# A change to a kernel

A Trainium2 kernel in Tile. Each change is traced through the code before it is run; then its result is given, and at the end why.

## The inputs

From the reference program:

~~~python
D_MODEL = 1024
BATCH = 1
SEQ = 256
DEPTH = 1
ATT_HEAD_DIM = 128
ATT_HEADS = 8
ATT_WIDTH = ATT_HEADS * ATT_HEAD_DIM
MOBA_BLOCK = 256
MOBA_TOPK = 3
MOBA_QCHUNK = 64
REL_BUCKETS = 32
REL_MAX_DIST = 2048
MLSTM_HEADS = 4
MLSTM_WIDTH = D_MODEL
MLSTM_HEAD_DIM = MLSTM_WIDTH // MLSTM_HEADS
MLSTM_CHUNK = 64
QKV_BLOCK = 4
CONV_WIDTH = 4
MIX_WIDTH = ATT_WIDTH + MLSTM_WIDTH
IN_COLS = 4 * ATT_WIDTH + 2 * MLSTM_WIDTH
RMS_EPS = 1e-6
LN_EPS = 1e-5
kernel_name = "hymba_moba_mlstm_sandwich"
_first_inputs = setup_inputs
_narrow_inputs = setup_inputs
~~~

The reference program's inputs, by name, type and shape:

~~~text
x: float32 [1, 256, 1024]
rel_bias: float32 [32, 8]
g_pre: float32 [1, 1024]
g_post: float32 [1, 1024]
w_in: float32 [1, 1024, 6144]
conv_w: float32 [1, 4, 1024]
conv_b: float32 [1, 1024]
wq_m: float32 [1, 256, 4, 4]
wk_m: float32 [1, 256, 4, 4]
wv_m: float32 [1, 256, 4, 4]
w_if: float32 [1, 3072, 8]
b_if: float32 [1, 8]
mh_norm: float32 [1, 1024]
skip: float32 [1, 1024]
w_out: float32 [1, 2048, 1024]
~~~

## The kernel

This version passes the check below.

~~~python
import math
from contextlib import ExitStack
import numpy as np
import concourse.bass as bass
import concourse.tile as tile
from concourse import mybir
from concourse._compat import with_exitstack
F32 = mybir.dt.float32
F32R = mybir.dt.float32r
AF = mybir.ActivationFunctionType
OP = mybir.AluOpType
PSUM = bass.MemoryType.PSUM
DRAM = bass.MemoryType.DRAM
P = 128
D = 1024
S = 256
KT = D // P
AH = 8
MH = 4
EH = 256
ROW = 6 * D
NEG = -1.0e30
REL_BUCKETS = 32
REL_MAX_DIST = 2048
RMS_EPS = 1e-6
LN_EPS = 1e-5
WAKE = 5
WAKE2 = 3
VWAIT = 1
GATES = 6
HEADS = 13
HSTEP = 2
ASTEP = 3
def dram(ap, offset, dims):
    return bass.AP(tensor=ap.tensor, offset=ap.offset + offset, ap=[list(d) for d in dims])
@with_exitstack
def hybrid_layer(ctx, tc, x, rel_bias, g_pre, g_post, w_in, conv_w, conv_b, wq_m, wk_m, wv_m,
                 w_if, b_if, mh_norm, skip, w_out, onehot, out):
    nc = tc.nc
    pe, act, dve, pool = nc.tensor, nc.scalar, nc.vector, nc.gpsimd
    cst = ctx.enter_context(tc.tile_pool(name="cst", bufs=1))
    wts = ctx.enter_context(tc.tile_pool(name="wts", bufs=3))
    wrk = ctx.enter_context(tc.tile_pool(name="wrk", bufs=2))
    psm = ctx.enter_context(tc.tile_pool(name="psm", bufs=8, space=PSUM))
    drm = ctx.enter_context(tc.tile_pool(name="drm", bufs=1, space=DRAM))
    ctx.enter_context(tc.manual_schedule())
    def bank(name):
        return psm.tile([P, 512], F32, tag="bank", name=name)
    def raw_tile(name):
        return wts.tile([P, 2048], F32, tag="raw", name=name, bufs=4)
    def half_kb(name, n):
        return wrk.tile([P, n], F32, tag="kb2", name=name, bufs=6)
    chunks = [("m", c, 4 * D + 256 * c) for c in range(4)]
    chunks += [("g", c, 3 * D + 256 * c) for c in range(4)]
    for pr in range(4):
        if pr == 3:
            chunks += [("z", c, 5 * D + 256 * c) for c in range(4)]
        chunks += [(kind, pr, base + 256 * pr) for kind, base in (("q", 0), ("k", D), ("v", 2 * D))]
    NIN = len(chunks)
    NALL = NIN + 8
    raws, his, los = {}, {}, {}
    def load(n, parts=1, only=None):
        if n >= NALL:
            return
        if n not in raws:
            raws[n] = raw_tile("raw%d" % n)
        r = raws[n]
        if n < NIN:
            r = r.rearrange("p (k c) -> p k c", c=256)
            w = KT // parts
            for i in only or range(parts):
                nc.sync.dma_start(r[:, i * w:(i + 1) * w, :],
                                  dram(w_in, i * w * P * ROW + chunks[n][2],
                                       [[ROW, P], [P * ROW, w], [1, 256]]))
        else:
            nc.sync.dma_start(r.rearrange("p (k c) -> p k c", c=D),
                              dram(w_out, order[n - NIN] * P * D, [[D, P], [P * D, 2], [1, D]]))
    def split_hi(n, i, parts=2):
        if n >= NALL:
            return
        if i == 0:
            his[n] = wts.tile([P, 2048], F32R, tag="hi", name="hi%d" % n)
        w = 2048 // parts
        sl = slice(i * w, (i + 1) * w)
        act.copy(his[n][:, sl], raws[n][:, sl])
    def split_lo(n, i, parts=2):
        if n >= NALL or n < 0:
            return
        if i == 0:
            los[n] = wts.tile([P, 2048], F32R, tag="lo", name="lo%d" % n)
        w = 2048 // parts
        sl = slice(i * w, (i + 1) * w)
        dve.tensor_tensor(los[n][:, sl], raws[n][:, sl], his[n][:, sl].bitcast(F32), OP.subtract)
    order = [8, 10, 12, 14, 0, 2, 4, 6]
    big = ctx.enter_context(tc.tile_pool(name="big", bufs=1))
    vecs = cst.tile([64, P], F32, name="vecs")
    xin = raw_tile("xin").rearrange("p (t d) -> p t d", d=D)
    nc.gpsimd.dma_start(vecs[0:8, :], dram(g_pre, 0, [[P, 8], [1, P]]))
    def load_x(c):
        for t in range(2):
            nc.sync.dma_start(xin[:, t, c * 512:(c + 1) * 512],
                              dram(x, t * P * D + c * 512, [[D, P], [1, 512]]))
    load_x(0)
    load(0, parts=4, only=(0, 1))
    load_x(1)
    load(0, parts=4, only=(2, 3))
    load(1, parts=2)
    ones = cst.tile([P, 256], F32, name="ones")
    dve.memset(ones, 1.0)
    ident = cst.tile([P, P], F32, name="ident")
    pool.affine_select(ident, ones[:, 0:P], pattern=[[1, P]], compare_op=OP.is_equal, fill=0.0,
                       base=0, channel_multiplier=-1)
    nhalf = cst.tile([P, 2], F32, name="nhalf")
    pool.memset(nhalf, -0.5)
    wake = wrk.tile([P, 2], F32, name="wake")
    act.activation(wake, ones[:, 0:2], AF.Silu)
    def stay_awake(n):
        wk = bank("wake")
        for _ in range(n):
            pe.matmul(wk[:, 0:P], ones[:, 0:P], ones[:, 0:P], start=True, stop=True)
    stay_awake(WAKE)
    cols = cst.tile([P, 64], F32, name="cols")
    hhi = cst.tile([P, KT, S], F32R, name="hhi")
    hlo = cst.tile([P, KT, S], F32R, name="hlo")
    xc = big.tile([P, KT, S], F32, name="xc")
    hp = {}
    def turn(k0):
        for k in range(k0, k0 + 4):
            hp[k] = bank("hp")
        for t in range(2):
            for k in range(k0, k0 + 4):
                pe.transpose(hp[k][:, t * P:(t + 1) * P], xin[:, t, k * P:(k + 1) * P], ident)
        if k0 == 0:
            vp = bank("vp")
            pe.transpose(vp[:, 0:8], vecs[0:8, :], ident[0:8, 0:8])
            dve.tensor_copy(cols[:, 0:8], vp[:, 0:8])
        for k in range(k0, k0 + 4):
            act.activation(hhi[:, k, :], hp[k][:, 0:S], AF.Copy, scale=cols[:, k:k + 1])
            dve.scalar_tensor_tensor(hlo[:, k, :], hp[k][:, 0:S], cols[:, k:k + 1],
                                     hhi[:, k, :].bitcast(F32), op0=OP.mult, op1=OP.subtract)
            if k % 2 == 1:
                split_hi(0, k // 2, parts=4)
                split_lo(0, k // 2, parts=4)
    rcol = cst.tile([P, 2], F32, name="rcol")
    rbc = cst.tile([P, S], F32, name="rbc")
    def rms_sums():
        junk = xc.rearrange("p a b -> p (a b)")
        ss = wrk.tile([P, 2], F32, name="ss")
        act.activation(junk[:, 0:D], xin[:, 0, :], AF.Square, accum_out=ss[:, 0:1])
        dve.scalar_tensor_tensor(junk[:, D:], xin[:, 1, :], 1.0, xin[:, 1, :], op0=OP.mult,
                                 op1=OP.mult, accum_out=ss[:, 1:2])
        return ss
    def rms_root(ss):
        dve.tensor_scalar(ss, ss, 1.0 / D, RMS_EPS, op0=OP.mult, op1=OP.add)
        pool.tensor_tensor(rcol, ss, nhalf, OP.pow)
    def rms_diag():
        dg = half_kb("dg", S)
        for t in range(2):
            dve.tensor_scalar(dg[:, t * P:(t + 1) * P], ident, rcol[:, t:t + 1], None, op0=OP.mult)
        return dg
    def rms_spread(dg):
        rp = bank("rp")
        pe.matmul(rp[:, 0:S], ones[:, 0:P], dg, start=True, stop=True)
        dve.tensor_copy(rbc, rp[:, 0:S])
    wgt = cst.tile([P, 16, 32], F32, name="wgt")
    sel = cst.tile([P, 8], F32, name="sel")
    bif = cst.tile([MH, 2], F32, name="bif")
    bd = big.tile([P, 16, P], F32R, tag="ym0", name="bd").bitcast(F32)
    bda, bdv = bd[:, 0:8, :], bd[:, 8:16, :]
    bias = cst.tile([P, AH, S], F32, name="bias")
    xm = big.tile([P, KT, S + 3], F32, tag="xm", name="xm")
    qp = big.tile([P, KT, S], F32, name="qp")
    v1 = big.tile([P, 2, MH, EH + 1], F32, tag="v1", name="v1")
    tmp = big.tile([P, KT, S], F32, tag="ym1", name="tmp").rearrange("p a b -> p (a b)")
    wb = cst.tile([P, 3, 8, 4], F32, name="wb")
    wk32 = tmp[0:32, 0:128].rearrange("p (t n) -> p t n", n=16)
    wif32 = tmp[0:32, 128:896].rearrange("p (t n) -> p t n", n=32)
    relm = cst.tile([REL_BUCKETS + 1, AH], F32, name="relm")
    oneh = tmp[0:REL_BUCKETS + 1, 896:1280]
    blk = cst.tile([P, 32], F32, name="blk")
    blt = cst.tile([32, P], F32, name="blt")
    def setup_early():
        pool.affine_select(blk, ones[:, 0:32], pattern=[[-4, 32]], compare_op=OP.is_ge, fill=0.0,
                           base=0, channel_multiplier=1)
        pool.affine_select(blk, blk, pattern=[[4, 32]], compare_op=OP.is_ge, fill=0.0,
                           base=3, channel_multiplier=-1)
        pool.affine_select(blt, ones[0:32, 0:P], pattern=[[1, P]], compare_op=OP.is_ge, fill=0.0,
                           base=0, channel_multiplier=-4)
        pool.affine_select(blt, blt, pattern=[[-1, P]], compare_op=OP.is_ge, fill=0.0,
                           base=3, channel_multiplier=4)
        pool.memset(xm[:, :, 0:3], 0.0)
        pool.memset(v1[:, :, :, EH:EH + 1], 1.0)
        pool.memset(relm[REL_BUCKETS:REL_BUCKETS + 1, :], NEG)
    for o, v, n in ((8, conv_w, 32), (40, conv_b, 8), (48, mh_norm, 8), (56, skip, 8)):
        nc.sync.dma_start(vecs[o:o + n, :], dram(v, 0, [[P, n], [1, P]]))
    for i, w in enumerate((wq_m, wk_m, wv_m)):
        nc.sync.dma_start(wb[:, i], dram(w, 0, [[4, P], [512, 8], [1, 4]]))
    nc.sync.dma_start(wk32, dram(wk_m, 0, [[16, 32], [512, 8], [1, 16]]))
    load(2)
    nc.sync.dma_start(wif32, dram(w_if, 0, [[32, 32], [1024, 24], [1, 32]]))
    nc.sync.dma_start(bif, dram(b_if, 0, [[1, MH], [MH, 2]]))
    nc.sync.dma_start(relm[0:REL_BUCKETS, :], rel_bias)
    nc.sync.dma_start(oneh, onehot)
    def setup():
        pool.memset(wgt, 0.0)
        yield 1
        vp2 = bank("vp2")
        pe.transpose(vp2[:, 0:64], vecs, ident[0:64, 0:64])
        dve.tensor_copy(cols[:, 8:64], vp2[:, 8:64])
        dve.tensor_reduce(sel, ident.rearrange("p (j g) -> p g j", g=32)[:, 0:8, :],
                          axis=mybir.AxisListType.X, op=OP.add)
        yield 1
        kr = bank("kr")
        pe.matmul(kr[:, 0:128], blt, wk32.rearrange("p t n -> p (t n)"), start=True, stop=True)
        qk = half_kb("qk", 128).rearrange("p (t j o) -> p t j o", j=4, o=4)
        dve.tensor_tensor(qk, wb[:, 0].unsqueeze(2).to_broadcast([P, 8, 4, 4]),
                          kr[:, 0:128].rearrange("p (t j o) -> p t j o", j=4, o=4), OP.mult)
        aqk = cst.tile([P, 8, 4], F32, name="aqk")
        dve.tensor_reduce(aqk, qk, axis=mybir.AxisListType.X, op=OP.add)
        dve.tensor_scalar(aqk, aqk, EH ** -0.5, None, op0=OP.mult)
        for t in range(8):
            for dst, src in ((bda, aqk), (bdv, wb[:, 2])):
                pool.tensor_tensor(dst[:, t, :].rearrange("p (m j) -> p m j", j=4),
                                   src[:, t, :].unsqueeze(1).to_broadcast([P, 32, 4]),
                                   blk.unsqueeze(2).to_broadcast([P, 32, 4]), OP.mult)
        yield 1
        weff = tmp[:, 1664:1856].rearrange("p (i t g) -> p i t g", i=3, g=8)
        for i in range(3):
            wr = bank("wr")
            pe.matmul(wr[:, 0:256], blt, wif32[:, 8 * i:8 * i + 8, :].rearrange("p t n -> p (t n)"),
                      start=True, stop=True)
            wf = half_kb("wf", 256).rearrange("p (t g o) -> p t g o", g=8, o=4)
            dve.tensor_tensor(wf, wb[:, i].unsqueeze(2).to_broadcast([P, 8, 8, 4]),
                              wr[:, 0:256].rearrange("p (t o g) -> p t g o", g=8, o=4), OP.mult)
            dve.tensor_reduce(weff[:, i], wf, axis=mybir.AxisListType.X, op=OP.add)
            if i < 2:
                yield 1
        dve.tensor_tensor(wgt[:, 0:8, 0:8], weff[:, 0], weff[:, 1], OP.add)
        dve.tensor_copy(wgt[:, 8:16, 0:8], weff[:, 2])
        yield 1
        bp = bank("bp")
        pe.matmul(bp[0:AH, 0:384], relm, oneh, start=True, stop=True)
        brow = tmp[0:AH, 1280:1664]
        dve.tensor_copy(brow, bp[0:AH, 0:384])
        bdr = drm.tile([AH, 384], F32, name="bdr")
        nc.gpsimd.dma_start(bdr, brow)
        btp = drm.tile([AH, P, S], F32, name="btp")
        nc.gpsimd.dma_start(btp, dram(bdr, P - 1, [[384, AH], [-1, P], [1, S]]))
        nc.gpsimd.dma_start(bias, btp.rearrange("h p k -> p h k"))
    side = []
    def spawn(gen, at):
        side.append([at, gen])
    def run_side(slot):
        for item in list(side):
            if item[0] <= slot:
                wait = next(item[1], None)
                if wait is None:
                    side.remove(item)
                else:
                    item[0] = slot + wait
    ymh = yml = None
    dl = cst.tile([P, MH, 384], F32, name="dl")
    gc = cst.tile([P, 4, MH], F32, name="gc")
    u = qp
    def conv(c, ps):
        dve.tensor_tensor(xm[:, 2 * c:2 * c + 2, 3:], ps, rb2, OP.mult)
        yield 1
        cv = half_kb("cv", 512).rearrange("p (i n) -> p i n", n=S)
        for i in range(2):
            f = 2 * c + i
            act.activation(cv[:, i], xm[:, f, 0:S], AF.Copy, scale=cols[:, 8 + f:9 + f])
        yield 1
        for i in range(2):
            f = 2 * c + i
            for j in range(1, 4):
                dve.scalar_tensor_tensor(cv[:, i], xm[:, f, j:j + S],
                                         cols[:, 8 + 8 * j + f:9 + 8 * j + f], cv[:, i],
                                         op0=OP.mult, op1=OP.add)
            yield 1
            act.activation(xc[:, f, :], cv[:, i], AF.Silu, bias=cols[:, 40 + f:41 + f])
        yield VWAIT
        vps = bank("vps").rearrange("p (t n) -> p t n", n=EH)
        for t in range(2):
            for i in range(2):
                f = 2 * c + i
                pe.matmul(vps[:, t, i * P:(i + 1) * P], xm[:, f, 3 + t * P:3 + (t + 1) * P],
                          bdv[:, f, :], start=True, stop=True)
        dve.tensor_copy(v1[:, :, c, 0:EH], vps)
        yield 1
        qps = bank("qps").rearrange("p (a n) -> p a n", n=S)
        for i in range(2):
            pe.matmul(qps[:, i, :], bda[:, 2 * c + i, :], xc[:, 2 * c + i, :], start=True, stop=True)
        act.copy(qp[:, 2 * c:2 * c + 2, :], qps)
    def row(name):
        return cst.tile([MH, S], F32, name=name)
    def gates():
        gp = bank("gp")
        for n in range(16):
            g = n % 4
            rhs = xc[:, n, :] if n < 8 else xm[:, n - 8, 3:]
            pe.matmul(gp[32 * g:32 * g + 32, 0:S], wgt[:, n, :], rhs, start=n < 4, stop=n >= 12,
                      tile_position=(0, 32 * g))
        gsb = half_kb("gsb", S)
        act.copy(gsb, gp[:, 0:S])
        yield 1
        gif = bank("gif").rearrange("p (a n) -> p a n", n=S)
        for a in range(2):
            pe.matmul(gif[0:MH, a, :], sel[:, 4 * a:4 * a + 4], gsb, start=True, stop=True)
        fb, lf, fc, ar, mx, nm, gd = [row(n) for n in ("fb", "lf", "fc", "ar", "mx", "nm", "gd")]
        dve.tensor_scalar(fb, gif[0:MH, 1, :], bif[:, 1:2], None, op0=OP.add)
        dve.scalar_tensor_tensor(lf, fb, -1.0, fb, op0=OP.mult, op1=OP.min)
        yield 1
        act.activation(lf, lf, AF.Exp)
        act.activation(lf, lf, AF.Ln, bias=1.0)
        yield 1
        dve.scalar_tensor_tensor(lf, fb, 0.0, lf, op0=OP.min, op1=OP.subtract)
        dve.tensor_tensor_scan(fc, ones[0:MH, :], lf, 0.0, OP.mult, OP.add)
        dve.scalar_tensor_tensor(ar, gif[0:MH, 0, :], bif[:, 0:1], fc, op0=OP.add, op1=OP.subtract)
        dve.tensor_tensor_scan(mx, ones[0:MH, :], ar, 0.0, OP.mult, OP.max)
        dve.tensor_scalar(nm, mx, -1.0, None, op0=OP.mult)
        dve.tensor_tensor(fb, fc, mx, OP.add)
        yield 1
        act.activation(gd, fb, AF.Exp, scale=-1.0)
        mdr = drm.tile([MH, S], F32, name="mdr")
        nc.gpsimd.dma_start(mdr, nm)
        nc.gpsimd.dma_start(dl[:, :, 0:S], dram(mdr, 0, [[0, P], [S, MH], [1, S]]))
        nc.gpsimd.dma_start(dl[:, :, S:], dram(mdr, P, [[0, P], [S, MH], [1, P]]))
        for o in (0, S):
            pool.affine_select(dl[:, :, o:o + P], dl[:, :, o:o + P], pattern=[[0, MH], [1, P]],
                               compare_op=OP.is_ge, fill=NEG, base=0, channel_multiplier=-1)
        yield 1
        cp = bank("cp")
        for i, (src, t) in enumerate(((ar, 0), (ar, 1), (gd, 0), (gd, 1))):
            pe.transpose(cp[:, 4 * i:4 * i + 4], src[:, t * P:(t + 1) * P], ident[0:MH, 0:MH])
        dve.tensor_copy(gc, cp[:, 0:16].rearrange("p (a h) -> p a h", h=MH))
    def mlstm_head(h):
        act.activation(dl[:, h, 0:S], dl[:, h, 0:S], AF.Exp, bias=gc[:, 0, h:h + 1])
        act.activation(dl[:, h, S:], dl[:, h, S:], AF.Exp, bias=gc[:, 1, h:h + 1])
        yield 1
        sp = bank("sp")
        for i in range(2):
            f = 2 * h + i
            pe.matmul(sp[:, 0:S], xc[:, f, 0:P], qp[:, f, :], start=i == 0, stop=i == 1)
        for i in range(2):
            f = 2 * h + i
            pe.matmul(sp[:, S:384], xc[:, f, P:], qp[:, f, P:], start=i == 0, stop=i == 1)
        g = half_kb("gmat", 384)
        dve.tensor_tensor(g, sp[:, 0:384], dl[:, h, :], OP.mult)
        yield 1
        st = wrk.tile([P, 2, 6], F32, name="st")
        mv = wrk.tile([P, 2, 2], F32, name="mv")
        den = wrk.tile([P, 2], F32, name="den")
        nps = []
        for t in range(2):
            n = bank("nps")
            pe.matmul(n[:, 0:EH + 1], g[:, t * P:(t + 1) * P], v1[:, 0, h, :], start=True, stop=t == 0)
            if t:
                pe.matmul(n[:, 0:EH + 1], g[:, S:], v1[:, 1, h, :], start=False, stop=True)
            nps.append(n)
        for t in range(2):
            dve.bn_stats(st[:, t, :], nps[t][:, 0:EH])
            dve.tensor_copy(den[:, t:t + 1], nps[t][:, EH:EH + 1])
            dve.bn_aggr(mv[:, t, :], st[:, t, :])
        al = wrk.tile([P, 2], F32, name="al")
        dve.scalar_tensor_tensor(al, den, -1.0, gc[:, 2:4, h], op0=OP.mult, op1=OP.max)
        dve.tensor_tensor(al, al, den, OP.max)
        dve.scalar_tensor_tensor(al, al, LN_EPS, al, op0=OP.mult, op1=OP.mult)
        dve.tensor_tensor(al, al, mv[:, :, 1], OP.add)
        pool.tensor_tensor(al, al, nhalf, OP.pow)
        be = wrk.tile([P, 2], F32, name="be")
        dve.scalar_tensor_tensor(be, mv[:, :, 0], -1.0, al, op0=OP.mult, op1=OP.mult)
        yield 1
        hn = wrk.tile([P, 2, EH], F32, name="hn")
        for t in range(2):
            act.activation(hn[:, t, :], nps[t][:, 0:EH], AF.Identity, bias=be[:, t:t + 1],
                           scale=al[:, t:t + 1])
        for e in range(2):
            f = 2 * h + e
            pool.tensor_scalar(u[:, f, :], xc[:, f, :], cols[:, 56 + f:57 + f], None, op0=OP.mult)
        yield 1
        ht = bank("ht").rearrange("p (e n) -> p e n", n=S)
        for e in range(2):
            for t in range(2):
                pe.transpose(ht[:, e, t * P:(t + 1) * P], hn[:, t, e * P:(e + 1) * P], ident)
        for e in range(2):
            f = 2 * h + e
            dve.scalar_tensor_tensor(u[:, f, :], ht[:, e, :], cols[:, 48 + f:49 + f], u[:, f, :],
                                     op0=OP.mult, op1=OP.add)
    gs, yah = {}, {}
    yal = cst.tile([P, 8, S], F32R, name="yal")
    ym = {}
    gq = {}
    rb2 = rbc.unsqueeze(1).to_broadcast([P, 2, S])
    def attend(h):
        qt, kt, vn = [gq[h // 2][:, i] for i in range(3)]
        i = h % 2
        sp = bank("as")
        pe.matmul(sp[:, 0:S], qt[:, i, P:], kt[:, i, :], start=True, stop=True)
        pe.matmul(sp[:, S:384], qt[:, i, 0:P], kt[:, i, 0:P], start=True, stop=True)
        e = half_kb("ae", 384)
        mn = wrk.tile([P, 2], F32, name="amn")
        rs = wrk.tile([P, 2], F32, name="ars")
        parts = ((0, 0, S), (1, S, 384))
        for a, o, z in parts:
            dve.tensor_tensor_reduce(e[:, o:z], sp[:, o:z], bias[:, h, S - (z - o):], -1.0, 3.0e38,
                                     OP.add, OP.min, mn[:, a:a + 1])
        yield 1
        for a, o, z in parts:
            act.activation(e[:, o:z], e[:, o:z], AF.Exp, scale=-1.0, bias=mn[:, a:a + 1],
                           accum_out=rs[:, a:a + 1])
        yield 1
        dve.reciprocal(rs, rs)
        for a, o, z in parts:
            dve.tensor_scalar(e[:, o:z], e[:, o:z], rs[:, a:a + 1], None, op0=OP.mult)
        yield 1
        tp = bank("atp")
        for n, o in enumerate((S, 0, P)):
            pe.transpose(tp[:, n * P:(n + 1) * P], e[:, o:o + P], ident)
        pt = half_kb("apt", 384)
        act.copy(pt, tp[:, 0:384])
        yield 1
        op = bank("ao")
        pe.matmul(op[:, 0:S], vn[:, 0, i * P:(i + 1) * P], pt[:, 0:S], start=True, stop=False)
        pe.matmul(op[:, P:S], vn[:, 1, i * P:(i + 1) * P], pt[:, S:], start=False, stop=True)
        y = half_kb("ay", S)
        dve.tensor_tensor(y, op[:, 0:S], gs[h], OP.mult)
        yield 1
        yah[h] = big.tile([P, S], F32R, tag="ya%d" % h, name="yah")
        act.copy(yah[h], y)
        yield 1
        dve.tensor_tensor(yal[:, h, :], y, yah[h].bitcast(F32), OP.subtract)
    def gate_a(c, ps):
        g = half_kb("g", 512).rearrange("p (a n) -> p a n", n=S)
        dve.tensor_tensor(g, ps, rb2, OP.mult)
        yield 1
        for i in range(2):
            h = 2 * c + i
            gs[h] = big.tile([P, S], F32, tag="ya%d" % h, name="gs")
            act.activation(gs[h], g[:, i], AF.Silu)
    def gate_z(c, ps):
        if c == 0:
            ym["h"] = big.tile([P, 8, S], F32R, tag="ym1", name="ymh")
            ym["l"] = big.tile([P, 8, S], F32R, tag="ym0", name="yml")
        z = half_kb("zs", 512).rearrange("p (a n) -> p a n", n=S)
        dve.tensor_tensor(z, ps, rb2, OP.mult)
        yield 1
        act.activation(z, z, AF.Silu)
        f = slice(2 * c, 2 * c + 2)
        yield 1
        dve.tensor_tensor(z, z, u[:, f, :], OP.mult)
        yield 1
        act.copy(ym["h"][:, f, :], z)
        yield 1
        dve.tensor_tensor(ym["l"][:, f, :], z, ym["h"][:, f, :].bitcast(F32), OP.subtract)
    def evacuate(n, ps, slot):
        kind, c, _ = chunks[n]
        if kind == "m":
            spawn(conv(c, ps), slot)
            if c == 3:
                spawn(gates(), slot + GATES)
                for h in range(MH):
                    spawn(mlstm_head(h), slot + HEADS + HSTEP * h)
        elif kind == "z":
            spawn(gate_z(c, ps), slot)
        else:
            if kind == "g":
                spawn(gate_a(c, ps), slot)
            elif kind == "q":
                gq[c] = big.tile([P, 3, 2, S], F32, tag=("ym1", "xm", "v1", "xm")[c], name="qkv")
                dve.scalar_tensor_tensor(gq[c][:, 0], ps, P ** -0.5, rb2, op0=OP.mult, op1=OP.mult)
            elif kind == "k":
                dve.tensor_tensor(gq[c][:, 1], ps, rb2, OP.mult)
            else:
                for t in range(2):
                    act.activation(gq[c][:, 2, t], ps[:, t], AF.Copy, scale=rcol[:, t:t + 1])
                spawn(attend(2 * c), slot + 1)
                spawn(attend(2 * c + 1), slot + ASTEP)
    def project(ps, n, m, ks, first, last):
        hi = his[n].rearrange("p (k c) -> p k c", c=256)
        lo = los[n].rearrange("p (k c) -> p k c", c=256)
        pairs = ((hi, hhi), (hi, hlo), (lo, hhi))
        for j in ks:
            wt, ht = pairs[j]
            for k in range(KT):
                a, b = wt[:, k, m * P:(m + 1) * P], ht[:, k, :]
                if chunks[n][0] == "v":
                    a, b = ht[:, k, m * P:(m + 1) * P], wt[:, k, :]
                pe.matmul(ps[:, m, :], a, b, start=first and j == ks[0] and k == 0,
                          stop=last and j == ks[-1] and k == KT - 1, skip_group_check=n == 0)
    def project_first(ps, k0, j):
        hi = his[0].rearrange("p (k c) -> p k c", c=256)
        lo = los[0].rearrange("p (k c) -> p k c", c=256)
        wt, ht = ((hi, hhi), (hi, hlo), (lo, hhi))[j]
        for k in range(k0, k0 + 4):
            for i in range(2):
                pe.matmul(ps[:, i, :], wt[:, k, i * P:(i + 1) * P], ht[:, k, :],
                          start=k == 0 and i == 0 and j == 0, stop=k == 7 and i == 1 and j == 2,
                          skip_group_check=True)
    def split_next(n, m):
        split_hi(n + 2, m)
        if m == 0:
            if n > 0:
                split_lo(n + 1, 1)
        else:
            split_lo(n + 2, 0)
        if m == 0 and n > 0:
            load(n + 3)
    turn(0)
    stay_awake(WAKE2)
    turn(4)
    setup_early()
    slot = 0
    done = None
    for n in range(NIN):
        ps = bank("proj").rearrange("p (m n) -> p m n", n=S)
        for m in range(2):
            if n == 1 and m == 1:
                rms_spread(dg)
            if done is not None and (n, m) != (1, 0):
                evacuate(*done, slot)
                done = None
            run_side(slot)
            if n == 0:
                if m == 0:
                    for j in range(3):
                        project_first(ps, 0, j)
                    split_hi(1, 0)
                    split_hi(1, 1)
                    ss0 = rms_sums()
                    split_lo(1, 0)
                    rms_root(ss0)
                    split_lo(1, 1)
                    dg = rms_diag()
                    spawn(setup(), 1)
                    load(3)
                else:
                    for j in range(3):
                        project_first(ps, 4, j)
            else:
                project(ps, n, m, (0, 1, 2), True, True)
            split_next(n, m)
            slot += 1
        done = (n, ps)
    pieces = ((0, 0, 512), (0, 512, 512), (1, 0, 512), (1, 512, 256), (1, 768, 256))
    acc = []
    def multiply_out(j, p):
        n = NIN + j
        t, c, w = pieces[p]
        for i in range(2):
            f = (order[j] + i) % 8
            yh, yl = (yah[f], yal[:, f]) if order[j] < 8 else (ym["h"][:, f], ym["l"][:, f])
            for q, (yt, wt) in enumerate(((yh, his[n]), (yl, his[n]), (yh, los[n]))):
                pe.matmul(acc[p][:, 0:w], yt[:, t * P:(t + 1) * P], wt[:, i * D + c:i * D + c + w],
                          start=j == 0 and i == 0 and q == 0, stop=j == 7 and i == 1 and q == 2)
    steps = [(((j,), (0, 1)), ((j,), (2, 3, 4))) for j in range(6)]
    steps += [(((6,), (0, 1)), ((7,), (0, 1))), (((6, 7), (2,)), ((6, 7), (3, 4)))]
    xr = go = None
    def finish(p, first, last):
        t, c, w = pieces[p]
        a = acc[p][:, 0:w]
        sq = half_kb("sq", 512)
        act.activation(sq[:, 0:w], a, AF.Square, accum_out=ss[t][:, p:p + 1])
        if first:
            dve.tensor_scalar(ms[t], ss[t][:, p:p + 1], 1.0 / D, RMS_EPS, op0=OP.mult, op1=OP.add)
        else:
            dve.tensor_scalar(ms[t], ss[t][:, p:p + 1], 1.0 / D, ms[t], op0=OP.mult, op1=OP.add)
        dve.tensor_tensor(ob[:, t, c:c + w], a, go[:, c:c + w], OP.mult)
        if last:
            pool.tensor_tensor(ms[t], ms[t], nhalf[:, 0:1], OP.pow)
    def store(t, c, w, queue):
        o = ob[:, t, c:c + w]
        dve.scalar_tensor_tensor(o, o, ms[t], xr[:, t, c:c + w], op0=OP.mult, op1=OP.add)
        queue.dma_start(dram(out, t * P * D + c, [[D, P], [1, w]]), o)
    ss = [wrk.tile([P, 8], F32, name="oss") for _ in range(2)]
    ms = [wrk.tile([P, 1], F32, name="oms") for _ in range(2)]
    for j in range(8):
        for m in range(2):
            if done is not None:
                evacuate(*done, slot)
                done = None
            run_side(slot)
            if not acc:
                acc = [bank("acc%d" % p) for p in range(5)]
            js, ps = steps[j][m]
            for p in ps:
                for jj in js:
                    multiply_out(jj, p)
                if j == 7 and m == 0:
                    finish(0, True, False)
                    finish(1, False, True)
                    store(0, 0, 512, nc.sync)
                    store(0, 512, 512, nc.sync)
                elif j == 7:
                    finish(p - 1, p == 3, False)
            split_next(NIN + j, m)
            slot += 1
        if j == 3:
            xr = raw_tile("xr").rearrange("p (t d) -> p t d", d=D)
            nc.sync.dma_start(xr, dram(x, 0, [[D, P], [P * D, 2], [1, D]]))
            go = raw_tile("go")
            nc.sync.dma_start(go[:, 0:D], dram(g_post, 0, [[0, P], [1, D]]))
            ob = raw_tile("ob").rearrange("p (t d) -> p t d", d=D)
    assert not side
    finish(4, False, True)
    store(1, 0, 384, nc.sync)
    store(1, 384, 384, nc.scalar)
    store(1, 768, 256, nc.sync)
_INS = ["x", "rel_bias", "g_pre", "g_post", "w_in", "conv_w", "conv_b", "wq_m", "wk_m", "wv_m",
        "w_if", "b_if", "mh_norm", "skip", "w_out"]
_OUT = ((1, S, D), "float32")
def _distance_onehot():
    hot = np.zeros((REL_BUCKETS + 1, 384), np.float32)
    half = REL_BUCKETS // 2
    for j in range(384):
        n = 255 - j
        if n < 0:
            b = REL_BUCKETS
        elif n < half:
            b = n
        else:
            b = half + int(math.log(n / half) / math.log(REL_MAX_DIST / half) * (REL_BUCKETS - half))
            b = min(b, REL_BUCKETS - 1)
        hot[b, j] = 1.0
    return hot
def kernel(**inputs):
    import concourse.bacc as _bacc
    import concourse.tile as _tile
    from concourse.bass_utils import run_bass_kernel_spmd as _run
    nc = _bacc.Bacc("TRN2", target_bir_lowering=False, num_devices=1)
    arrays, args = {}, []
    for name in _INS:
        a = np.ascontiguousarray(inputs[name])
        arrays["in_%s_dram" % name] = a
        args.append(nc.dram_tensor("in_%s_dram" % name, a.shape, mybir.dt.from_np(a.dtype),
                                   kind="ExternalInput").ap())
    hot = _distance_onehot()
    arrays["in_onehot_dram"] = hot
    args.append(nc.dram_tensor("in_onehot_dram", hot.shape, F32, kind="ExternalInput").ap())
    args.append(nc.dram_tensor("out_0_dram", _OUT[0], F32, kind="ExternalOutput").ap())
    with _tile.TileContext(nc) as tc:
        hybrid_layer(tc, *args)
    r = _run(nc, [arrays], core_ids=[0])
    return r.results[0]["out_0_dram"]
~~~

## The check

Each version is built for the chip and then run in the instruction-level simulator with its race detector on. The run must end, and the outputs must be finite and agree with the reference within bounds. A version can fail by a data race, a semaphore race, a deadlock, NaN or inf, wrong values, a read of memory that it has not written, or a refusal by the build. The simulator fills memory that was never written with NaN and refuses most reads of bytes that still belong to an earlier tile. Tile gives a tile its slot at its first write; tiles of one tag take their slots in the order in which the code first writes them, while other ready work may be reordered; a deadlock over slots is found when the kernel is built.

## Change 1, to the kernel above

~~~diff
--- before.py
+++ after.py
@@ -27,8 +27,9 @@
 WAKE = 5
 WAKE2 = 3
 VWAIT = 1
-GATES = 6
-HEADS = 13
+CONV = (1, 2, 3, 4)
+GATES = 9
+HEADS = 17
 HSTEP = 2
 ASTEP = 3
 def dram(ap, offset, dims):
@@ -59,16 +60,14 @@
     NIN = len(chunks)
     NALL = NIN + 8
     raws, his, los = {}, {}, {}
-    def load(n, parts=1, only=None):
+    def load(n, parts=1):
         if n >= NALL:
             return
-        if n not in raws:
-            raws[n] = raw_tile("raw%d" % n)
-        r = raws[n]
+        r = raws[n] = raw_tile("raw%d" % n)
         if n < NIN:
             r = r.rearrange("p (k c) -> p k c", c=256)
             w = KT // parts
-            for i in only or range(parts):
+            for i in range(parts):
                 nc.sync.dma_start(r[:, i * w:(i + 1) * w, :],
                                   dram(w_in, i * w * P * ROW + chunks[n][2],
                                        [[ROW, P], [P * ROW, w], [1, 256]]))
@@ -95,15 +94,14 @@
     big = ctx.enter_context(tc.tile_pool(name="big", bufs=1))
     vecs = cst.tile([64, P], F32, name="vecs")
     xin = raw_tile("xin").rearrange("p (t d) -> p t d", d=D)
-    nc.gpsimd.dma_start(vecs[0:8, :], dram(g_pre, 0, [[P, 8], [1, P]]))
+    nc.scalar.dma_start(vecs[0:8, :], dram(g_pre, 0, [[P, 8], [1, P]]))
     def load_x(c):
         for t in range(2):
             nc.sync.dma_start(xin[:, t, c * 512:(c + 1) * 512],
                               dram(x, t * P * D + c * 512, [[D, P], [1, 512]]))
     load_x(0)
-    load(0, parts=4, only=(0, 1))
     load_x(1)
-    load(0, parts=4, only=(2, 3))
+    load(0, parts=4)
     load(1, parts=2)
     ones = cst.tile([P, 256], F32, name="ones")
     dve.memset(ones, 1.0)
@@ -128,12 +126,12 @@
         for k in range(k0, k0 + 4):
             hp[k] = bank("hp")
         for t in range(2):
+            if k0 == 0 and t == 1:
+                vp = bank("vp")
+                pe.transpose(vp[:, 0:8], vecs[0:8, :], ident[0:8, 0:8])
+                dve.tensor_copy(cols[:, 0:8], vp[:, 0:8])
             for k in range(k0, k0 + 4):
                 pe.transpose(hp[k][:, t * P:(t + 1) * P], xin[:, t, k * P:(k + 1) * P], ident)
-        if k0 == 0:
-            vp = bank("vp")
-            pe.transpose(vp[:, 0:8], vecs[0:8, :], ident[0:8, 0:8])
-            dve.tensor_copy(cols[:, 0:8], vp[:, 0:8])
         for k in range(k0, k0 + 4):
             act.activation(hhi[:, k, :], hp[k][:, 0:S], AF.Copy, scale=cols[:, k:k + 1])
             dve.scalar_tensor_tensor(hlo[:, k, :], hp[k][:, 0:S], cols[:, k:k + 1],
@@ -146,9 +144,9 @@
     def rms_sums():
         junk = xc.rearrange("p a b -> p (a b)")
         ss = wrk.tile([P, 2], F32, name="ss")
-        act.activation(junk[:, 0:D], xin[:, 0, :], AF.Square, accum_out=ss[:, 0:1])
-        dve.scalar_tensor_tensor(junk[:, D:], xin[:, 1, :], 1.0, xin[:, 1, :], op0=OP.mult,
-                                 op1=OP.mult, accum_out=ss[:, 1:2])
+        for t in range(2):
+            act.activation(junk[:, t * D:(t + 1) * D], xin[:, t, :], AF.Square,
+                           accum_out=ss[:, t:t + 1])
         return ss
     def rms_root(ss):
         dve.tensor_scalar(ss, ss, 1.0 / D, RMS_EPS, op0=OP.mult, op1=OP.add)
@@ -264,7 +262,7 @@
     u = qp
     def conv(c, ps):
         dve.tensor_tensor(xm[:, 2 * c:2 * c + 2, 3:], ps, rb2, OP.mult)
-        yield 1
+        yield CONV[c]
         cv = half_kb("cv", 512).rearrange("p (i n) -> p i n", n=S)
         for i in range(2):
             f = 2 * c + i
@@ -487,15 +485,15 @@
                     a, b = ht[:, k, m * P:(m + 1) * P], wt[:, k, :]
                 pe.matmul(ps[:, m, :], a, b, start=first and j == ks[0] and k == 0,
                           stop=last and j == ks[-1] and k == KT - 1, skip_group_check=n == 0)
-    def project_first(ps, k0, j):
+    def project_first(ps, k0):
         hi = his[0].rearrange("p (k c) -> p k c", c=256)
         lo = los[0].rearrange("p (k c) -> p k c", c=256)
-        wt, ht = ((hi, hhi), (hi, hlo), (lo, hhi))[j]
-        for k in range(k0, k0 + 4):
-            for i in range(2):
-                pe.matmul(ps[:, i, :], wt[:, k, i * P:(i + 1) * P], ht[:, k, :],
-                          start=k == 0 and i == 0 and j == 0, stop=k == 7 and i == 1 and j == 2,
-                          skip_group_check=True)
+        for j, (wt, ht) in enumerate(((hi, hhi), (hi, hlo), (lo, hhi))):
+            for k in range(k0, k0 + 2):
+                for i in range(2):
+                    pe.matmul(ps[:, i, :], wt[:, k, i * P:(i + 1) * P], ht[:, k, :],
+                              start=k == 0 and i == 0 and j == 0,
+                              stop=k == 7 and i == 1 and j == 2, skip_group_check=True)
     def split_next(n, m):
         split_hi(n + 2, m)
         if m == 0:
@@ -522,20 +520,20 @@
             run_side(slot)
             if n == 0:
                 if m == 0:
-                    for j in range(3):
-                        project_first(ps, 0, j)
+                    project_first(ps, 0)
+                    project_first(ps, 2)
                     split_hi(1, 0)
                     split_hi(1, 1)
                     ss0 = rms_sums()
                     split_lo(1, 0)
+                    split_lo(1, 1)
                     rms_root(ss0)
-                    split_lo(1, 1)
                     dg = rms_diag()
                     spawn(setup(), 1)
                     load(3)
                 else:
-                    for j in range(3):
-                        project_first(ps, 4, j)
+                    project_first(ps, 4)
+                    project_first(ps, 6)
             else:
                 project(ps, n, m, (0, 1, 2), True, True)
             split_next(n, m)
~~~

### Trace

1. The diff, hunk by hunk.
   - Constants: `CONV = (1, 2, 3, 4)` is new, `GATES` goes 6 to 9, and `HEADS` goes 13 to 17. These are slot offsets for the side generators.
   - `load`: `only` is dropped and a raw tile is created on every call (tag `raw`, 4 slots).
   - The `g_pre` load into `vecs[0:8]` moves from the gpsimd queue to the scalar queue. Chunk 0 loads after both halves of `x`.
   - `turn`: `vp` (tag `bank`) is allocated and transposed between the t=0 and t=1 transposes.
   - `rms_sums`: both squares go to ScalarE, writing `junk` (a view of `xc`) and `ss`.
   - `conv`: the first yield becomes `CONV[c]`.
   - `project_first`: it covers two k and all three products per call, and is called with k0 = 0, 2, 4, 6.
   - In slot 0, `split_lo(1, 1)` is issued before `rms_root`.

2. Does `load` ever hit one n twice? The calls are `load(0, parts=4)`, `load(1, parts=2)`, `load(2)`, `load(3)`, then `load(n + 3)` from `split_next` only with n > 0, so 4 and up. Each n occurs once. The tag's first writes go xin, raw0, raw1, raw2, and then raw3 needs a slot that one of them frees. `load(3)` is issued after `rms_sums`, the last reader of `xin`. This closes.

3. Is the scalar-queue load legal, and are its bytes written before the read? It is a plain load with no cast, which the Trainium skill's DMA page allows from ACT. `pe.transpose(vp[:, 0:8], vecs[0:8, :], ...)` depends on that tile write, so Tile inserts the wait. `vp` is one bank: after the first `wake` and hp0 to hp3 it is the sixth tile. The second `wake` is seventh and hp4 is eighth. hp5 to hp7 take slots freed by earlier `bank` tiles, whose last accesses are issued before `turn(4)`. `vp` shares no bank with the open hp tiles.

4. `project_first`: which matmul is first and which is last? First is k0=0, j=0, k=0, i=0, with start. The i=1 columns then find their bits clear and overwrite. The PSUM page of the Trainium skill gives that behaviour for disjoint columns after one first_mm. Last is k=7, i=1, j=2, with stop. The calls (0,1), (2,3), (4,5), (6,7) add 8 × 3 products per half, as before. `hhi`, `hlo`, `his[0]` and `los[0]` are all written by `turn`. Values hold.

5. `rms_sums` and the reorder: `ss[:, 0:1]` and `ss[:, 1:2]` are both written by ScalarE accumulators before `rms_root` reads `ss`. `junk` spans 2048 columns, and `xc` has no content yet. `split_lo(1, 1)` reads `his[1]`, completed by `split_hi(1, 1)` earlier. Closed.

6. Slot arithmetic for `conv`. Chunk n occupies slots 2n and 2n+1, and is evacuated at 2(n+1), except n=0, which the test `(n, m) != (1, 0)` delays to slot 3. So the convs start at 3, 4, 6 and 8. After the first piece, `cv` is made at s+C, the taps j = 1 to 3 run at s+C+1 for i = 0 and at s+C+2 for i = 1, the final Silu at s+C+3, `vps` at s+C+4 and `qps` at s+C+5. For c=0: cv at 4, qps at 9. For c=1: cv at 6, qps at 11. For c=2: cv at 9, qps at 14. For c=3: cv at 12, last Silu 15, vps 16, qps 17. `ps` is read only before the first yield, so no projection bank is held longer.

7. Does `gates` start early? It starts at 8 + 9 = 17. `xc` is complete at 15 and `xm` at 8. Its pieces fall at 17, 18, 19, 20, 21 and 22, so `gc` is written at 22. Heads start at 8 + 17 + 2h = 25, 27, 29 and 31. Inputs precede readers.

8. Do the later heads outlive a buffer that is reused? A head's pieces are: exp at b, `sp` and `g` at b+1, the `nps` matmuls at b+2, `hn` at b+3, `ht` at b+4. `v1` is read at b+2 by `pe.matmul(n[:, 0:EH + 1], g[...], v1[:, 0, h, :], ...)`, thus at slots 27, 29, 31 and 33. In the passing code the heads began at 21, 23, 25 and 27, and the reads fell at 23, 25, 27 and 29.

9. Who takes over tag `v1`? `gq[c] = big.tile([P, 3, 2, S], F32, tag=("ym1", "xm", "v1", "xm")[c], name="qkv")` with c=2. The chunks are m at 0–3, g at 4–7, then q0 at n=8, q1 at 11 and q2 at 14; z comes only after, at 17–20. q2 is evacuated at slot 2 × 15 = 30. Its first write is the VectorE `dve.scalar_tensor_tensor(gq[c][:, 0], ps, ...)`. Pool `big` has `bufs=1`, so this write must wait until every access of the old `v1` tile is done. In the passing code the last read is at 29, one slot before; here two remain, at 31 (h=2) and 33 (h=3).

10. Can VectorE get past that write to free it? In slot 30 `evacuate(*done, slot)` comes before `run_side(slot)`. Head 2 began at 29, so its `dve.tensor_tensor(g, sp[:, 0:384], dl[:, h, :], OP.mult)` is issued at slot 30, after the blocked write on the same VectorE queue. `tc.manual_schedule()` is entered, so the written order is the queue order, and the Trainium skill's PSUM page states that VectorE's queue is strict FIFO. Head 2's `nps` matmuls need that `g`, and the release of `v1` needs those matmuls. The cycle is: q2 write → release of `v1` → nps of head 2 → `g` → behind the q2 write. Head 3 (g at 32, nps at 33) adds a second one.

11. The other tags: `xm` is taken by q1 at slot 24, and its last reads are at 16 and 17, so it is free. `ym1` (`tmp`) is taken by q0 at slot 18, after `setup` ended its issue at slot 7. `u` is finished by head 3 at 35, and `gate_z(0)` reads it at 38. These close.

12. Forecast: values and operands in the head of the kernel hold, and only the one-slot `v1` tag fails. The cycle of step 10 follows from fixed slot numbers on every schedule. It is a wait over a slot that should surface as a deadlock when the kernel is built, before any stale read could be simulated.

Verdict before the run: it deadlocks (chance of passing: 3 in 100).

### Result

The version deadlocked.

~~~text
DeadlockException: Deadlock detected!
Tile raw20_1716 (needed by I-1717, InstDMACopy from kernel.py::71) is waiting for a slot of tag 'raw' of pool 'wts' (bufs=4); all of that tag's slots are held by raw16_1255, raw17_1366, raw18_1486, raw19_1607.
Tile qkv_1441 (needed by I-1442, InstTensorScalarPtr from kernel.py::468) is waiting for a slot of tag 'v1' of pool 'big' (bufs=1); all of that tag's slots are held by v1_116.
If the tiles on a line above must be live at the same time, raise bufs= for their tag or give some of them another tag.
  line 638, in kernel: with _tile.TileContext(nc) as tc:
~~~

## Trying a fix

Steps 9 and 10 found it: `qkv_1441` is q2's tile, written at slot 30 while `v1_116` awaits reads at 31 and 33. `raw20_1716` follows: `split_lo(16, 1)`, behind that write, holds `raw16_1255`. `HEADS` must be at most 13, and `GATES` at most 8 so that `gc` precedes head 0.

~~~diff
--- before.py
+++ after.py
@@ -29,6 +29,6 @@
 VWAIT = 1
 CONV = (1, 2, 3, 4)
-GATES = 9
-HEADS = 17
+GATES = 8
+HEADS = 13
 HSTEP = 2
 ASTEP = 3
~~~

Heads start at 21, 23, 25 and 27, so the last `v1` read is issued at 29, before q2's write at 30. Gates run from 16 to 21, after the last Silu at 15. At slot 21 the order of `side` puts the `gc` write before head 0. The staggered `CONV` stays, and at most a few `kb2` tiles overlap. The remaining risk is a fault in the changed opening that the deadlock hid. Chance of passing: 90 in 100.

The patched version passed the check.

The run confirms that the deadlock is gone and that the rest of the change passes; the patched version was not run on a chip. The patch cures the fault. It gives up the later heads and one slot of the gates' delay. "`HEADS` must be at most 13" is stricter than the rule. With `HSTEP = 2` and `HEADS = 14`, head 3's `g` would be issued at slot 29, ahead of q2's write on VectorE. Its `v1` reads at slot 30 are on TensorE and are not queued behind that write, so this cycle would not close. `HEADS = 15` would put that `g` at slot 30, behind the write. The bound of 8 on `GATES` goes with `HEADS = 13`: with `HEADS = 14`, `GATES = 9` would still write `gc` ahead of head 0 at slot 22. A smaller `HSTEP` also ends the reads earlier. None of these settings was run. Neither constant was tested alone.

## Why change 1 failed

The deciding rule comes from the check and the message: a tile gets its slot at its first write, and under `bufs=1` that write waits until the old tile is released. An instruction that leads to the release must not be queued behind that write on the same engine. Before the change, `HEADS = 13` ended the heads' reads one slot ahead of q2's first write.

On a chip. The build stops while the instructions are being ordered, so no program exists and nothing reaches a chip.

The trace in hindsight. Steps 8 to 10 decided it. Recounted, their numbers hold, as do conv's slots in step 6, the gate pieces 17 to 22 in step 7 and `setup` ending at 7 in step 11.

The trace did not foresee the `raw` line; step 12's "only the one-slot `v1` tag fails" holds for the cause, since `raw` is stalled behind the same write. The patched version shows that the reordering of `project_first`, the moved `vp`, the scalar-queue load and the `CONV` delays pass the check together. No step rested on left-out lines.

To carry over. When side work is delayed in a manually scheduled kernel, recount the slot of each old tile's last read against the next first write under the same one-slot tag, and check whether the instructions that lead to that read are queued behind the write on its engine.
